# A change to a kernel

A Trainium2 kernel in raw Bass. Each change is traced through the code before it is run; then its result is given, and at the end why.

## The inputs

From the reference program:

~~~python
D_MODEL = 1024
BATCH = 1
SEQ = 256
DEPTH = 1
CTX_LEN = 256
GRID_W = 64
MIX_W = D_MODEL
F_W = MIX_W // 2
F_GROUPS = 4
F_GROUP_W = F_W // F_GROUPS
DN_W = MIX_W - F_W
DN_HEADS = 4
DK = DN_W // DN_HEADS
DV = DN_W // DN_HEADS
QK_W = DN_HEADS * DK
V_W = DN_HEADS * DV
CONV_CH = 2 * QK_W + V_W
W_IN = F_W + CONV_CH + V_W + 4 * DN_HEADS
CONV_K = 3
CHUNK = 64
N_GROUPS = 4
EXPERTS_PER_GROUP = 8
N_EXPERTS = N_GROUPS * EXPERTS_PER_GROUP
TOP_K = 2
D_EXPERT = D_MODEL // 2
MOE_BLOCK = 128
EPS = 1e-6
DEPTH_2 = 2
N_MEM = 256
ROPE_THETA = 500000.0
Q_BLOCK = 128
MLA_HEADS = 8
MLA_NOPE = 64
MLA_ROPE = 32
MLA_V = 64
MLA_Q_LORA = 384
MLA_KV_LORA = 256
SGU_GROUPS = 4
SGU_GROUP_DIM = 64
SGU_WIDTH = SGU_GROUPS * SGU_GROUP_DIM
SGU_CHUNK = 128
DIFF_HEADS = 4
DIFF_QK_DIM = 32
DIFF_V_DIM = 2 * DIFF_QK_DIM
DIFF_ROT = (2 * DIFF_QK_DIM) // 4 // 2
MIX_WIDTH = MLA_HEADS * MLA_V + SGU_WIDTH + DIFF_HEADS * DIFF_V_DIM
P_CQ = MLA_Q_LORA
P_CKV = MLA_KV_LORA
P_KR = MLA_ROPE
def setup_inputs(seed=0):
    out = dict(first_inputs(seed))
    for name, value in second_inputs(seed + 1).items():
        if name != "x":
            out[name + "_2"] = value
    return out
def setup_inputs(seed=0):
    import zlib
    import numpy as np
    out = dict(_drawn_inputs(seed))
    spreads = {}
    factors = {'c_ctx': 3.241,
     'b_mod': 3.002,
     'norm1_g': 4.751,
     'onorm_g': 5.153,
     'norm2_g': 4.104,
     'b_group': 34.559,
     'b_router': 6.402,
     'mla_cq_g_2': 8.0,
     'mla_ckv_g_2': 4.325,
     'diff_lam_k1_2': 3.22,
     'diff_lam_k2_2': 3.563,
     'ffn_conv_b_2': 5.746,
     'sgu_norm_g_2': 3.955,
     'sgu_b_s_2': 4.087,
     'diff_sub_g_2': 3.681}
    for name, (base, spread) in spreads.items():
        noise = np.random.default_rng([zlib.crc32(name.encode()), seed]).standard_normal(out[name].shape)
        drawn = base * np.exp(spread * noise) if base else spread * noise
        out[name] = jnp.asarray(drawn.astype(out[name].dtype))
    for name, factor in factors.items():
        out[name] = (out[name] * factor).astype(out[name].dtype)
    return out
~~~

## The kernel

This version passes the check below. Parts that the changes do not touch are left out, as marked.

~~~python
from contextlib import ExitStack
import concourse.bass as bass
from concourse import mybir
F32 = mybir.dt.float32
I32 = mybir.dt.int32
ALU = mybir.AluOpType
ACT = mybir.ActivationFunctionType
AX = mybir.AxisListType
P = 128
D = 1024
T = 256
TT = T // P
KC = D // P
EPS = 1e-6
H1 = 4
NEXP, NGRP, EPG = 32, 4, 8
# ... lines 17 to 19 left out
SLOT = 2048
SLOTS = 12
NEG = -1.0e30
BLK = 32
MLA_H, MLA_D, MLA_R = 8, 96, 32
# ... lines 25 to 27 left out
LAYERS = 2
SLOTN = 64
TSLOT = SLOTN // TT
PAIRS = NEXP // 2
FFN_PAIRS = DFF // 256
LATE = 9
UP_SUMS = 2 * (FFN_PAIRS - 1)
W_SUMS, SUMS_AT = UP_SUMS + 15 + FFN_PAIRS, {"win": 0, "mix": 5, "q": 8, "mem": 11, "ffn": 14}
# ... lines 36 to 44 stand in the diff
C_FIRST = 2 * P + 16 + N_FREQ
S_PRE = S_MOD_A + S_IN + S_MOD_B + S_OUT
# ... lines 47 to 56 stand in the diff
        out[name] = (at, n)
        at += n
# ... lines 59 to 69 left out
def constants():
    import numpy as np
    c = np.zeros((P, N_CST), np.float32)
    def put(name, a):
        o, n = CST[name]
        c[:, o:o + n] = np.asarray(a, np.float64).reshape(P, n)
# ... lines 76 to 90 left out
    put("invf", np.tile(np.concatenate([f1, f2]), (P, 1)))
    put("first4", np.tile(np.arange(4, 0, -1), (P, 1)))
    put("first8", np.tile(np.arange(8, 0, -1), (P, 1)))
    put("iota", np.tile(np.arange(TSLOT), (P, 1)))
    return c, np.ascontiguousarray(dft, np.float32)
def trunk_kernel(nc, stream, par_d, row_d, cst_d, dft_d, xc_d, mem_d, pos_d, sguw_d, out_d):
    ctx = ExitStack()
    with ctx:
# ... lines 99 to 102 left out
        ring = sb("ring", [P, SLOTS, SLOT])
# ... lines 104 to 106 left out
        xT = sb("xT", [P, KC, T])
# ... lines 108 to 110 left out
        arena = sb("arena", [P, 21504])
        extra = sb("extra", [P, 4096])
        ps = ctx.enter_context(nc.psum_tensor("ps", [P, 8, 512], F32))
        def view(t, at, *dims):
            n = 1
            for d in dims:
                n *= d
            v = t[:, at:at + n]
            if len(dims) == 2:
                v = v.rearrange("p (a b) -> p a b", a=dims[0])
            elif len(dims) == 3:
                v = v.rearrange("p (a b c) -> p a b c", a=dims[0], b=dims[1])
            return v
# ... lines 124 to 126 left out
        def PR(name, *dims):
            o, n = PAR[name]
            return view(par, o, *(dims or (n,)))
# ... lines 130 to 132 left out
        ident, ones = C("ident"), C("ones")
        sm_at = [0]
        def S(*dims):
            n = 1
            for d in dims:
                n *= d
            v = view(small, sm_at[0], *dims)
            sm_at[0] += n
            assert sm_at[0] <= 1600
            return v
        def bank(b, *dims):
            n = 1
            for d in dims:
                n *= d
            k = -(-n // 512)
            v = ps[:, b:b + k, :].rearrange("p a b -> p (a b)")[:, 0:n]
            if len(dims) == 2:
                v = v.rearrange("p (a b) -> p a b", a=dims[0])
            elif len(dims) == 3:
                v = v.rearrange("p (a b c) -> p a b c", a=dims[0], b=dims[1])
            return v
# ... lines 154 to 181 left out
        r1v = S(7, TT)
        comb, routed, rank_next = S(TT, 32), S(TT, 32), S(TT, 36)
        rank = rank_next[:, :, 0:32]
        load, rounds_f = S(32), S(4)
        graw = S(4, 16)
# ... lines 187 to 192 stand in the diff
        gate_w = [par[:, PAR["wgates"][0] + 16 * c:PAR["wgates"][0] + 16 * c + 32] for c in range(KC)]
        grow = A(18080, 2 * T)
# ... lines 195 to 241 left out
        sq = A(2048, KC, T)
# ... lines 243 to 253 left out
        memN = A(4608, KC, T)
        memsq = A(2048, KC, T)
        shB = A(9088, KC, P)
        memn0 = A(14208, KC, T)
        xslots = [extra[:, 0:SLOT], extra[:, SLOT:2 * SLOT], arena[:, 19456:19456 + SLOT]]
        kvw = A(0, KC, 2 * P)
        km0, vm0 = view(extra, 0, KC, T), view(extra, 2048, TT, D)
# ... lines 261 to 273 left out
        PTb = [A(at, TT, T) for at in (17728, 18240, 19264, 19776)]
        ot = A(18752, TT, 256)
# ... lines 276 to 282 stand in the diff
        ca = A(8704, 2, 4, T)
        f_all = [A(6656 + 512 * i, 2, T) for i in range(4)] + [A(10752 + 512 * i, 2, T) for i in range(2)] \
            + [view(extra, 512 * i, 2, T) for i in range(5)]
        f_sums = [view(extra, 2560 + 512 * i, 4, P) for i in range(3)]
# ... lines 287 to 298 left out
        v_step, a_step = sem("v_step"), sem("a_step")
# ... lines 300 to 319 left out
        gu_ps, sg_ok, hid_ok, moe_ps = sem("gu_ps"), sem("sg_ok"), sem("hid_ok"), sem("moe_ps")
# ... lines 321 to 326 left out
        kv_full, kv_ps, kv_ev = sem("kv_full"), sem("kv_ps"), sem("kv_ev")
        full_x = sem("slots_full_extra")
        full2 = [sem(f"slot_full_late{i}") for i in range(LATE)]
        late_ps, late_ev = sem("late_ps"), sem("late_ev")
        shB_ok, sh_ps = [sem("shift_" + n) for n in ("in", "ps")]
        xq_ok, xs_ps, xr_ok, xc_ok, hc_ok = [sem("norm_" + n) for n in ("sq", "sum", "root", "x", "h")]
        y_sum, yg_ok = sem("proj_y"), sem("proj_yg")
        xp_ok = sem("norm_pairs")
# ... lines 335 to 338 left out
        sc_ps, max_ok, exp_ok, p_ok, pt_ps, pt_ev, o2_ps, o2_ev = [
# ... lines 340 to 344 left out
        up_ps, tap_ok, conv2_ok, gelu_ok, f_ok, wsum_ok, cb_ok = [
            sem("ffn_" + n) for n in ("up", "tap", "conv", "gelu", "f", "sums", "joined")]
# ... lines 347 to 354 left out
        wq = [A(10752, 4, 4, P), A(2048, 4, 4, P)]
        def sums_at(l, part, n):
            return W_SUMS * l + SUMS_AT[part] + n
        def joins_at(l, part, n):
            return W_JOINS * l + JOINS_AT[part] + n
# ... lines 360 to 370 stand in the diff
            v = v.rearrange("p (k h q m) -> p h k q m", k=2, h=2, q=4)
            return v[:, 0, 0], v[:, 0, 1], v[:, 1, 0], v[:, 1, 1]
        def ffn_blocks(l, n):
            slot = ring[:, (BASE + ffn_slot(l, n) % LATE) % SLOTS, :]
# ... lines 375 to 384 left out
        def _(sp):
# ... lines 386 to 402 left out
            def quad_kv(g, done):
                if done is not None:
                    sp.wait_ge(kv_ps, done)
                sp.dma_start(kvw, stream[g + (S_PRE + S_MOE)]).then_inc(kv_full, 16)
            def pair_slots(js, at, freed):
                for j in js:
                    if freed is not None:
                        sp.wait_ge(free, freed + (S_PRE + j + 1 - SLOTS))
                    sp.dma_start(moe_slot(j), stream[at + (S_PRE + j)]).then_inc(full[(BASE + j) % SLOTS], 16)
            first, rest = range(XSLOTS), range(XSLOTS, SLOTS)
            sp.wait_ge(o_ps, 2)
            sp.dma_start(xslots[2], stream[S_PRE + 2]).then_inc(full_x, 16)
# ... lines 415 to 446 stand in the diff
                return ring[:, (BASE + j) % SLOTS, :]
            for j in range(LATE):
                sp.wait_ge(free, rounds * S_MOE + (S_PRE + j + 1 - SLOTS))
                sp.dma_start(late_slot(j), stream[S_LATE + j]).then_inc(full2[j], 16)
            with sp.Fori(0, n2 // LATE - 1) as r:
                for j in range(LATE):
                    sp.wait_ge(free2, r * LATE + (j + 1))
                    sp.dma_start(late_slot(j), stream[r * LATE + (S_LATE + LATE + j)]).then_inc(full2[j], 16)
            for m in range(n2 // LATE * LATE, n2):
                sp.wait_ge(free2, m - LATE + 1)
                sp.dma_start(late_slot(m % LATE), stream[S_LATE + m]).then_inc(full2[m % LATE], 16)
        def late_jobs():
            at, n = {}, KV_START
            for l in range(LAYERS):
# ... lines 461 to 467 stand in the diff
        LATE_JOBS = late_jobs()
        @block.gpsimd
        def _(pool):
            nc.gpsimd.memset(arena[:, 6144:12960], 0.0).then_inc(fill_ok, 1)
            def tt(out, a, b, op=ALU.mult):
                return nc.gpsimd.tensor_tensor(out, a, b, op)
            steps = [0]
            def link(ins):
                steps[0] += 1
                ins.then_inc(pl_step, 1)
                pool.wait_ge(pl_step, steps[0])
# ... lines 479 to 504 left out
            def mem_gain(dst, l):
                for c in range(KC):
                    i = nc.gpsimd.tensor_scalar(dst[:, c, :], memN[:, c, :], PR(f"mem_kv{l}")[:, c:c + 1], None, ALU.mult)
                i.then_inc(mem_ok, 1)
# ... lines 509 to 516 stand in the diff
                    i = tt(sq[:, 0:2, :], sq[:, 0:2, :], sq[:, c:c + 2, :], ALU.add)
                    if c == 2:
                        link(i)
                i.then_inc(xp_ok, 1)
            def ffn(l):
                def third(n):
                    j = ffn_slot(l, n)
                    pool.wait_ge(full2[j % LATE], 16 * (j // LATE + 1))
                    if n == 0:
                        pool.wait_ge(hc_ok, 24 * l + 24)
# ... lines 527 to 556 left out
            def link(ins):
                reached(mark(ins))
# ... lines 559 to 561 left out
            def signal(ins, s, wait=True):
                counts[s.name] = counts.get(s.name, 0) + 1
                ins.then_inc(s, 1)
                if wait:
                    eng.wait_ge(s, counts[s.name])
                return counts[s.name]
            return signal
        @block.tensor
        def _(pe):
# ... lines 571 to 574 left out
            def mm(out, lhsT, rhs, start=True, stop=True, inc=None, tr=False, skip=False):
                if tr:
                    i = nc.tensor.transpose(out, lhsT, rhs)
                else:
                    i = nc.tensor.matmul(out, lhsT, rhs, start=start, stop=stop, skip_group_check=skip)
                if inc is not None:
                    i.then_inc(inc, 1)
                elif pend[0]:
                    i.then_inc(free2 if late[0] else free, pend[0])
                    pend[0] = 0
                return i
            def arrive():
                n = pos[0]
                pos[0] += 1
                if late[0]:
                    pe.wait_ge(full2[n % LATE], 16 * (n // LATE + 1))
                    return BASE + n % LATE
                pe.wait_ge(full[pre_slot(n)], 16 * pre_turn(n))
                return pre_slot(n)
            def release():
                pend[0] += 1
# ... lines 596 to 980 left out
            def stats(c):
# ... lines 982 to 998 left out
                for t in range(TT):
                    mm(bank(3 + 2 * t, KC, P)[:, c, :], xm[:, c, t * P:t * P + P], ident, tr=True,
                       inc=tok_ps if c == KC - 1 else None)
# ... lines 1002 to 1027 left out
            def gather(k):
                for c in (2 * k, 2 * k + 1):
                    place = bank(gather_bank[k], 2, 4 * SLOTN)[:, c % 2, :].rearrange("p (e t n) -> p t e n", e=4, t=TT)
                    for t in range(TT):
                        mm(place[:, t], h2tok[:, t, c * P:c * P + P], sel[:, t].rearrange("p e n -> p (e n)"),
                           inc=g_ps if c % 2 and t else None)
            def scatter(t):
                for o in range(KC):
                    mm(bank(4 + o // 2, 2, T)[:, o % 2, t * P:t * P + P], ytok[:, t, o * P:o * P + P], selT[:, t, :],
                       False, False, skip=True)
            pe.wait_ge(sel_ok, 1)
            for k in range(4):
                if k == 3:
                    pe.wait_ge(hG_ok, 1)
# ... lines 1042 to 1050 stand in the diff
                    def at(k, c):
                        return r * (PAIRS * k) + i * (2 * k) + ((2 * i0 + q) * k + c)
                    def arrive_moe(j):
                        pos = (BASE + j) % SLOTS
                        if j >= XSLOTS:
                            pe.wait_ge(full[pos], at(16, 16 * (pre_fills(pos) + 1)))
                        elif first and q == 0:
                            pe.wait_ge(full_x, r * (16 * XSLOTS) + 16 * XSLOTS)
                            return xslots[j].rearrange("p (c n) -> p c n", c=KC)
                        else:
                            pe.wait_ge(full[pos], r * (16 * (PAIRS - 1)) + i * 32 + (16 * (2 * i0 + q) + 16 * pre_fills(pos)))
                        return ring[:, pos, :].rearrange("p (c n) -> p c n", c=KC)
                    def turn_hidden():
                        pe.wait_ge(hid_ok, at(1, 1))
                        for k in range(4):
                            mm(bank(2, 4, P)[:, k, :], hid[:, k * P:k * P + P], ident, tr=True,
                               inc=tr_ps if k == 3 else None)
                    for j in range(4):
# ... lines 1069 to 1071 left out
                        for c in range(KC):
                            if q == 0 and j == 0 and c % 2 == 0:
                                pe.wait_ge(hG_ok, quads(4, 1 + c // 2))
                            for e in range(2):
                                last = c == KC - 1
                                at_e = (2 * q + e) * SLOTN
                                mm(bank(2 + j % 2, 512)[e * SLOTN:e * SLOTN + SLOTN, j // 2 * T:j // 2 * T + T],
                                   hG[:, c, at_e:at_e + SLOTN], n[e][:, c, :], c == 0, last,
# ... lines 1080 to 1105 stand in the diff
                    else:
                        pe.wait_ge(sel_ok, quads(1, 2))
                        gather(0)
                        pe.wait_ge(selT_ok, quads(1, 2))
# ... lines 1110 to 1112 left out
                        pe.wait_ge(hG_ok, quads(4, 5))
                        gather(3)
                    pe.wait_ge(hidT_ok, at(1, 1))
                    for o in range(2):
                        n = [arrive_moe(8 + 2 * o + e).rearrange("p (k d) n -> p k (d n)", k=4) for e in range(2)]
                        if o and q:
                            pe.wait_ge(hG_ok, quads(4, 7))
# ... lines 1120 to 1124 left out
                        for e in range(2):
                            release()
# ... lines 1127 to 1136 stand in the diff
            for t in range(TT):
                scatter(t)
            pos[0] = 0
            late[0] = True
            mm(bank(0, 1), ident, ident[:, 0:1], inc=moe_ps)
            ljobs, kvn = [0], [0]
            def late_bank():
                j = ljobs[0]
                if j >= 2:
                    pe.wait_ge(late_ev, j - 1)
                ljobs[0] += 1
                return j % 2
            def late_a(s, half, mov, h_at=None, within=None):
                b = late_bank()
                for c in range(KC):
                    if within and c == 2:
                        within()
                    if h_at is not None:
                        pe.wait_ge(hc_ok, h_at + c + 1)
                    mm(bank(b, T), wA(s, c, half), mov[:, c, :], c == 0, c == KC - 1, late_ps if c == KC - 1 else None)
            def late_b(s, src, toks, lo, n, kc=KC, width=None, within=None):
                b = late_bank()
                for i, t in enumerate(toks):
                    for c in range(kc):
                        if within and c == 2:
                            within()
                        last = c == kc - 1
                        mm(bank(b, len(toks) * n)[:, i * n:i * n + n], src[:, c, t * P:t * P + P],
                           wB(s, c, lo, n, kc, width), c == 0, last,
                           late_ps if last and i == len(toks) - 1 else None)
            kv_slot, gains = [None], [0]
            def mem_kv(n, within=None):
                for _ in range(n):
                    j = kvn[0]
                    kvn[0] += 1
                    if j == 0:
                        pe.wait_ge(mem_ok, 4)
# ... lines 1174 to 1182 stand in the diff
                for c in (0, 1, 6, 7) if k in PAIRED else range(KC):
                    if k in PAIRED and c < 2:
                        pe.wait_ge(xp_ok, PAIRED.index(k) + 1)
                    else:
                        pe.wait_ge(xq_ok, 8 * k + c + 1)
                    mm(bank(3, T), ones, sq[:, c, :], c == 0, c == KC - 1, xs_ps if c == KC - 1 else None)
# ... lines 1189 to 1204 left out
            def out_proj(k, src, chunk_ready):
                l, o = (k - 2) // 6, (k - 2) % 6 // 2
                assert pos[0] == out_slot(l, o)
                for n in range(4):
# ... lines 1209 to 1213 left out
                    for half in range(2):
                        for c in range(KC):
                            if n == 0 and half == 0:
                                chunk_ready(c)
# ... lines 1218 to 1230 stand in the diff
                    mem_kv(KV_GAP[1])
                else:
                    sums(k)
                if second:
# ... lines 1235 to 1246 stand in the diff
                q0 = LATE_JOBS[f"q{l}"]
                assert pos[0] == win_slot(l)
                for k in range(3):
                    s = arrive()
# ... lines 1251 to 1279 left out
                def turn(k):
# ... lines 1281 to 1283 left out
                    if k < 2:
                        for c in range(2):
                            for t in range(TT):
                                mm(bank(b, 2, T)[:, c, t * P:t * P + P],
                                   dt_[:, t, k * 256 + c * P:k * 256 + c * P + P], ident, tr=True,
                                   inc=tq_ps if c and t else None)
# ... lines 1290 to 1419 left out
                def heads_ready(c):
                    if c == 0:
# ... lines 1422 to 1432 stand in the diff
                    else:
                        if k:
# ... lines 1435 to 1455 left out
                def up_first():
                    ahead = l + 1 == LAYERS
# ... lines 1458 to 1460 left out
                    for w in range(2):
                        s = arrive()
                        for half in range(2):
                            for c in range(KC):
                                last = c == KC - 1
# ... lines 1466 to 1525 left out
        def _(act):
# ... lines 1527 to 1553 left out
            def root(dst, src, n):
                return A_(dst, src, ACT.Sqrt, scale=1.0 / n, bias=EPS)
# ... lines 1556 to 1782 left out
            act.wait_ge(moe_ps, 1)
            root(rs[:, T:2 * T], bank(3, T), D).then_inc(root_ok, 1)
            for c in range(KC):
                act.wait_ge(proj_ev, 22 + c)
                A_(sq[:, c, :], xT[:, c, :], ACT.Square).then_inc(sq_ok, 1)
            act.wait_ge(ss_ps, 2)
            root(rst, bank(7, TT), D).then_inc(root_ok, 1)
            act.wait_ge(gate_v, 4)
            for t in range(TT):
                act.wait_ge(tok_ps, t + 1)
                A_(h2tok[:, t, :], bank(3 + 2 * t, D), ACT.Copy, scale=rst[:, t:t + 1]).then_inc(norm_ok, 1)
            act.wait_ge(gate_v, 5)
            A_(r4a, r4a, ACT.Exp)
# ... lines 1796 to 1822 stand in the diff
                ljobs[0] += 1
                return (ljobs[0] - 1) % 2
            def late_out(dst, src, fn=ACT.Copy):
                A_(dst, src, fn).then_inc(late_ev, 1)
            def evac_kv(n):
                for _ in range(n):
                    j = kvn[0]
# ... lines 1830 to 1839 stand in the diff
                act.wait_ge(xs_ps, k + 1)
                root(rs[:, 0:T], bank(3, T), D).then_inc(xr_ok, 1)
            def y_squares(m, y, g):
                A_(warm, C("ones")[:, 0:1], ACT.Sqrt)
                if m % 3 == 2:
                    for p in range(4):
                        act.wait_ge(cb_ok, joins_at(m // 3, "down", p + 1))
                        A_(sq[:, 2 * p:2 * p + 2, :], ffn_out.rearrange("p (h q) t -> p q h t", h=2)[:, p], ACT.Square)\
                            .then_inc(xq_ok, 2)
# ... lines 1849 to 1852 left out
                for n in range(4):
# ... lines 1854 to 1859 left out
                    A_(sq[:, 2 * n:2 * n + 2, :], out, ACT.Square).then_inc(xq_ok, 2)
# ... lines 1861 to 1891 stand in the diff
                x0 = 16 + 24 * l
                act.dma_start(sguw, sguw_d[l]).then_inc(ld_sgu, 16)
                for j in (0, 1, 4):
                    b = late_take()
# ... lines 1896 to 1898 left out
                act.wait_ge(late_ev, ljobs[0] - 1)
                act.wait_ge(cb_ok, joins_at(l, "win", 1))
                A_(sq[:, 0:5, :], cv, ACT.Square).then_inc(cq_ok, 1)
                act.wait_ge(cs_ps, l + 1)
                root(rs[:, 0:T], bank(3, T), 384)
                root(rs[:, T:2 * T], bank(3, 2 * T)[:, T:2 * T], 256).then_inc(sm_ok, 1)
# ... lines 1905 to 1907 left out
                root(st8b, st8b, 64).then_inc(sm_ok, 1)
                b = late_take()
                late_out(zt[:, :, 0:T], bank(b, TT, T), ACT.Gelu_apprx_tanh)
                def turned_in(k):
# ... lines 1912 to 1915 left out
                    else:
                        dst = (QT if k < 6 else KT)[0:MLA_D, 2 * ((k - 2) % 4):2 * ((k - 2) % 4) + 2, :]
                        A_(dst, src[0:MLA_D], ACT.Copy).then_inc(tq_ev, 1)
# ... lines 1919 to 1929 stand in the diff
                    act.wait_ge(pt_ps, g + 1)
# ... lines 1931 to 1974 left out
                root(st8, st8, 64).then_inc(sm_ok, 1)
                exps(4)
                for u in range(4, 12):
# ... lines 1978 to 1980 left out
                    if u in (6, 9):
                        b = late_take()
                        late_out(cat[:, 4 + 2 * (u // 8):6 + 2 * (u // 8), :], bank(b, 2, T))
                    if u > 4 and u % 2 == 0:
# ... lines 1985 to 1996 stand in the diff
                evac_qm(3)
# ... lines 1998 to 2008 left out
                for i in range(FFN_PAIRS):
# ... lines 2010 to 2017 left out
                    for k in range(4):
# ... lines 2019 to 2021 left out
                        a = A_(ca[:, q, k, :], cb[:, q, k, :] if i else bank(2 + k // 2, 2, T)[:, k % 2, :], ACT.Identity,
                               bias=PR(f"fbias{l}")[:, ch:ch + 1], scale=PR(f"fconv{l}", 3, 44)[:, 1, ch:ch + 1])
# ... lines 2024 to 2036 left out
        def _(dve):
# ... lines 2038 to 2040 left out
            MUL, ADD, SUB, MAX = ALU.mult, ALU.add, ALU.subtract, ALU.max
            def tt(out, a, b, op=MUL):
                return V.tensor_tensor(out, a, b, op)
            def ts(out, a, s1, op0, s2=None, op1=None):
                return V.tensor_scalar(out, a, s1, s2, op0, op1) if op1 is not None else V.tensor_scalar(out, a, s1, None, op0)
# ... lines 2046 to 2349 left out
            def quad(v, at):
                return v[:, :, at].unsqueeze(3).to_broadcast([P, TT, 4, TSLOT])
# ... lines 2352 to 2382 left out
                    def quads(k, c):
                        return r * (PAIRS // 2 * k) + i * k + c
# ... lines 2385 to 2420 left out
            def scaled(dst, k, g, done):
                x_rstd(k)
                for c in range(KC):
                    stt(dst[:, c, :], xT[:, c, :], g[:, c:c + 1], rs[:, 0:T], MUL, MUL).then_inc(done, 1)
# ... lines 2425 to 2438 left out
            for l in range(LAYERS):
# ... lines 2440 to 2448 left out
                def weight_sums(n, to):
                    dve.wait_ge(full2[n % LATE], 16 * (n // LATE + 1))
                    a11, a12, a21, a22 = blocks(ring[:, (BASE + n % LATE) % SLOTS, :])
                    link(tt(to[:, 0], a21, a22, ADD))
                    tt(to[:, 2], a11, a21, SUB)
                    link(tt(to[:, 1], to[:, 0], a11, SUB))
                    tt(to[:, 3], a12, to[:, 1], SUB).then_inc(wsum_ok, 1)
# ... lines 2456 to 2532 left out
                def gating():
# ... lines 2534 to 2539 left out
                    signal(i, ob_ok)
                    dve.wait_ge(late_ev, e0 + 6)
                    signal(tt(ob, ob, zt[:, :, 0:256]), ot_ok)
                def maxima(u):
# ... lines 2544 to 2552 stand in the diff
                    n = 4 if u < 4 else 2
                    link(V.reciprocal(rinv[:, q, 0:n], rsum[:, q, 0:n]))
# ... lines 2555 to 2592 left out
                def out_sums(v, o):
                    for n in range(2):
                        if n == 0:
                            token_sums(v)
                        weight_sums(out_slot(l, o) + n + 1, ws[n])
                    for n in range(2):
# ... lines 2599 to 2612 stand in the diff
                        join((6, 0)[u - 12], halves(qm[:, 2 * u - 22, :]), halves(qm[:, 2 * u - 21, :]), u % 2)
# ... lines 2614 to 2619 left out
                if l + 1 == LAYERS:
                    dve.wait_ge(up_ps, (UP_SUMS + 1) * l + 1)
                    tt(bank(2, 2, T), bank(2, 2, T), over(rs[:, 0:T], [P, 2, T])).then_inc(hc_ok, 1)
# ... lines 2623 to 2636 left out
                def slot_sums(n):
# ... lines 2638 to 2640 left out
                    if n >= UP_SUMS:
                        i = n - UP_SUMS
                        dve.wait_ge(f_ok, FFN_PAIRS * l + i + 1)
                        v, to = f_all[i], f_sums[i % 3]
# ... lines 2645 to 2651 left out
                    to = wf[n % 3]
# ... lines 2653 to 2677 left out
def kernel(**inputs):
# ... lines 2679 to 2683 left out
    at = [0]
    def put(t):
        stream[at[0]:at[0] + t.shape[0], :, :t.shape[2]] = t
        at[0] += t.shape[0]
# ... lines 2688 to 2693 left out
    for i in range(PAIRS):
        pair = slice(2 * i, 2 * i + 2)
        g, u = [np.stack([tiles(w, 256) for w in a[n][0, pair]], 1) for n in ("w_gate", "w_up")]
        put(np.stack([g, u], 1).reshape(8, P, SLOT))
        put(np.stack([tiles(w, 512) for w in a["w_down"][0, pair]], 1).reshape(4, P, SLOT))
# ... lines 2699 to 2704 stand in the diff
        wp[:, :672] = w[:, :672]
        wp[:, 768:] = w[:, 672:]
        win = tiles(wp, 256)
        put(win[[0, 1, 2, 5, 6, 7, 4, 3]])
# ... lines 2709 to 2726 stand in the diff
    def set_par(name, v):
# ... lines 2728 to 2776 left out
~~~

## The check

Each version is built for the chip and then run in the instruction-level simulator with its race detector on. The run must end, and the outputs must be finite and agree with the reference within bounds. A version can fail by a data race, a semaphore race, a deadlock, NaN or inf, wrong values, a read of memory that it has not written, or a refusal by the build. The simulator fills memory that was never written with NaN and refuses most reads of bytes that still belong to an earlier tile.

## Change 1, to the kernel above

~~~diff
--- before.py
+++ after.py
@@ -36,9 +36,8 @@
 W_JOINS, JOINS_AT = UP_SUMS + 14, {"win": 0, "mix": 4, "q": 6, "mem": 8, "ffn": 10, "down": 10 + UP_SUMS}
 Y_SUMS, Y_AT = 18, {"win": 0, "mix": 4, "q": 8, "mem": 10, "ffn": 14}
 QUADS = PAIRS // 2
-KV_QUADS, XSLOTS = 6, 3
-KV_AT = QUADS - KV_QUADS
-KV_START, KV_GAP = 2 * KV_AT, (1, 2, 1)
+XSLOTS = 3
+KV_START, KV_MIX, KV_GAP = 4, 2, (1, 2, 1)
 S_MOD_A, S_MOD_B, S_IN, S_OUT = 8, 16, 10, 4
 S_EXP = 6
 PAIRED = [k for k in range(2, 1 + 6 * LAYERS) if k % 2 == 0 or k < 6 * LAYERS - 2]
@@ -47,10 +46,10 @@
 BASE = 4
 N_FIRST = 9 * KC + 16 * KC + 9 * 12
 S_MOE = S_EXP * NEXP
-S_KV = KV_QUADS
+S_KV = QUADS
 S_LAYER = 8 + 2 + 1 + 4 + 4 + 4 + 3 * FFN_PAIRS
 S_LATE = S_PRE + S_MOE + S_KV
-S_ALL = S_LATE + KV_AT + 8 + LAYERS * S_LAYER
+S_ALL = S_LATE + 8 + LAYERS * S_LAYER
 def offsets(sizes):
     at, out = 0, {}
     for name, n in sizes:
@@ -187,6 +186,7 @@
         mx, nmx, rsum, rinv = S(2, 4), S(2, 4), S(2, 4), S(2, 4)
         lam_p, lam_s, nlam = S(2, 32), S(4), S(2)
         st8, st8b = S(8), S(8)
+        rt, rts, nrt = S(TT), S(TT), S(TT)
         def A(at, *dims):
             return view(arena, at, *dims)
         ctxT = A(0, KC, T)
@@ -276,7 +276,7 @@
         dqT, dkT = A(2048, 2, T), A(2560, 2, T)
         ob = A(8192, TT, 256)
         sguw = A(3584, 4, P)
-        memn, km = [view(ring[:, (BASE + LATE + n) % SLOTS, :], 0, KC, T) for n in range(2)]
+        km = view(ring[:, (BASE + LATE + 1) % SLOTS, :], 0, KC, T)
         vm = view(ring[:, (BASE + LATE + 2) % SLOTS, :], 0, TT, D)
         qm = A(12800, KC, T)
         cat2, yb2 = A(8704, KC, T), A(6656, KC, T)
@@ -360,11 +360,11 @@
         def y_at(l, part, n):
             return Y_SUMS * l + Y_AT[part] + n
         def win_slot(l):
-            return KV_START // 2 + (S_LAYER + 6) * l
+            return KV_START // 2 + (S_LAYER + 5) * l
         def out_slot(l, k):
-            return win_slot(l) + (11, 21)[k]
+            return win_slot(l) + (11, 20)[k]
         def up_slot(l, i):
-            return win_slot(l) + 25 + 2 * (l == 0) + 2 * i
+            return win_slot(l) + 24 + 2 * (l == 0) + 2 * i
         def ffn_slot(l, n):
             return up_slot(l, 1) + n
         def down_blocks(v):
@@ -415,32 +415,27 @@
             pair_slots(range(XSLOTS, SLOTS - BASE), 0, None)
             pair_slots(first, SLOTS, None)
             pair_slots(range(SLOTS - BASE, SLOTS), 0, 0)
-            pair_slots(rest, SLOTS, SLOTS)
-            for p in range(2, 2 * KV_AT):
-                pair_slots(range(SLOTS), p * SLOTS, p * SLOTS)
             sp.wait_ge(norm_ok, 8)
             quad_kv(0, None)
-            for p in range(2 * KV_AT, 2 * KV_AT + 2):
-                pair_slots(range(SLOTS), p * SLOTS, p * SLOTS)
-            with sp.Fori(0, KV_QUADS - 1) as i:
+            pair_slots(rest, SLOTS, SLOTS)
+            with sp.Fori(0, QUADS - 1) as i:
                 quad_kv(i + 1, i * 2 + 2)
-                for p in range(2 * KV_AT + 2, 2 * KV_AT + 4):
+                for p in (2, 3):
                     pair_slots(range(SLOTS), i * (2 * SLOTS) + p * SLOTS, i * (2 * SLOTS) + p * SLOTS)
             sp.wait_ge(rounds_ok, 1)
             rounds = sp.value_load(rounds_i[0:1, 0:1], min_val=1, max_val=T // SLOTN)
             with sp.If(rounds > 1):
                 with sp.Fori(1, rounds) as r:
-                    sp.wait_ge(kv_ev, r * (2 * KV_QUADS))
+                    sp.wait_ge(kv_ev, r * (2 * QUADS))
                     for j in first:
                         sp.dma_start(xslots[j], stream[S_PRE + j]).then_inc(full_x, 16)
                     pair_slots(rest, 0, r * S_MOE)
                     pair_slots(first, SLOTS, r * S_MOE)
+                    quad_kv(0, r * (2 * QUADS))
                     pair_slots(rest, SLOTS, r * S_MOE + SLOTS)
-                    for p in range(2, 2 * KV_AT):
-                        pair_slots(range(SLOTS), p * SLOTS, r * S_MOE + p * SLOTS)
-                    with sp.Fori(0, KV_QUADS) as i:
-                        quad_kv(i, r * (2 * KV_QUADS) + i * 2)
-                        for p in range(2 * KV_AT, 2 * KV_AT + 2):
+                    with sp.Fori(0, QUADS - 1) as i:
+                        quad_kv(i + 1, r * (2 * QUADS) + i * 2 + 2)
+                        for p in (2, 3):
                             pair_slots(range(SLOTS), i * (2 * SLOTS) + p * SLOTS, r * S_MOE + i * (2 * SLOTS) + p * SLOTS)
             n2 = S_ALL - S_LATE
             def late_slot(j):
@@ -461,7 +456,7 @@
                 at[f"in{l}"] = n
                 at[f"uq{l}"] = n + 6
                 at[f"ukv{l}"] = n + 10
-                n += 14 + 2 + sum(KV_GAP)
+                n += 14 + 2 + KV_MIX
                 at[f"q{l}"] = n
                 n += 4 + (2 * sum(KV_GAP) if l == 0 else 0)
             return at
@@ -509,8 +504,7 @@
             pool.wait_ge(mem_ok, 2)
             pool.wait_ge(sel_ok, 1)
             mem_gain(memn0, 0)
-            pool.wait_ge(moe_ps, 2)
-            mem_gain(memn, 1)
+            mem_gain(memN, 1)
             def pair_sums(k):
                 for c in (2, 4):
                     pool.wait_ge(xq_ok, 8 * k + c + 2)
@@ -1042,9 +1036,7 @@
                 gather(k)
             pe.wait_ge(rounds_ok, 1)
             rounds = pe.value_load(rounds_i[0:1, 0:1], min_val=1, max_val=T // SLOTN)
-            def quad(r, i, i0=0, kv=False, first=False):
-                def kvs(k, c):
-                    return r * (KV_QUADS * k) + i * k + c
+            def quad(r, i, i0, first=False):
                 def quads(k, c):
                     return r * (QUADS * k) + i * k + (i0 * k + c)
                 for q in range(2):
@@ -1080,26 +1072,24 @@
                                    gu_ps if last and e and j == 3 else None)
                         for e in range(2):
                             release()
-                        if kv and q == 0 and j == 1:
+                        if q == 0 and j == 1:
                             pe.wait_ge(mem_ok, 3)
-                            pe.wait_ge(kv_full, kvs(16, 16))
+                            pe.wait_ge(kv_full, quads(16, 16))
                             for c in range(KC):
                                 mm(bank(0, T), kvw[:, c, 0:P], memn0[:, c, :], c == 0, c == KC - 1,
                                    kv_ps if c == KC - 1 else None)
                     if q == 0:
-                        if kv:
-                            for t in range(TT):
-                                for c in range(KC):
-                                    last = c == KC - 1
-                                    mm(bank(1, TT, P)[:, t, :], memn0[:, c, t * P:t * P + P], kvw[:, c, P:2 * P], c == 0,
-                                       last, kv_ps if last and t else None)
+                        for t in range(TT):
+                            for c in range(KC):
+                                last = c == KC - 1
+                                mm(bank(1, TT, P)[:, t, :], memn0[:, c, t * P:t * P + P], kvw[:, c, P:2 * P], c == 0,
+                                   last, kv_ps if last and t else None)
                         pe.wait_ge(selT_ok, quads(1, 1))
                         scatter(0)
                         turn_hidden()
                         scatter(1)
                         pe.wait_ge(swt_ok, quads(1, 1))
-                        if kv:
-                            pe.wait_ge(kv_ev, kvs(2, 2))
+                        pe.wait_ge(kv_ev, quads(2, 2))
                         for t in range(TT):
                             mm(bank(1, T)[:, t * P:t * P + P], selw[:, t].rearrange("p e n -> p (e n)"), ident, tr=True,
                                inc=selw_ps if t else None)
@@ -1127,10 +1117,9 @@
                 mm(bank(1, 1), ident, ident[:, 0:1])
                 assert not pend[0]
             with pe.Fori(0, rounds) as r:
-                for k in range(KV_AT):
-                    quad(r, 0, k, first=k == 0)
-                with pe.Fori(0, KV_QUADS) as i:
-                    quad(r, i, KV_AT, True)
+                quad(r, 0, 0, True)
+                with pe.Fori(0, QUADS - 1) as i:
+                    quad(r, i, 1)
             pe.wait_ge(ylow_ok, rounds * PAIRS + 1)
             pe.wait_ge(yhigh_ok, rounds * PAIRS + 1)
             pe.wait_ge(selT_ok, rounds * (PAIRS // 2) + 1)
@@ -1174,9 +1163,9 @@
                     if j % 2 == 0:
                         kv_slot[0] = arrive()
                     if j < 8:
-                        late_a(kv_slot[0], j % 2, memn, None, within)
+                        late_a(kv_slot[0], j % 2, memN, None, within)
                     else:
-                        late_b(kv_slot[0], memn, (j % 2,), 0, T, within=within)
+                        late_b(kv_slot[0], memN, (j % 2,), 0, T, within=within)
                     if j % 2:
                         release()
             def sums(k):
@@ -1218,13 +1207,15 @@
                             mm(bank(4 + n, 2, T)[:, half, :], wA(s, c, half), src[:, c, :], c == 0, c == KC - 1,
                                y_sum if half and c == KC - 1 else None)
                     release()
-            def mem_first(j):
-                if j % 2 == 0:
-                    kv_slot[0] = arrive()
-                    late_a(kv_slot[0], 0, memn0)
-                else:
-                    late_b(kv_slot[0], memn0, range(TT), P, P)
-                    release()
+            def token_squares(k):
+                for c in (0, 1, 6, 7):
+                    if c < 2:
+                        pe.wait_ge(xp_ok, PAIRED.index(k) + 1)
+                    else:
+                        pe.wait_ge(xq_ok, 8 * k + c + 1)
+                    for t in range(TT):
+                        mm(bank(3, TT)[:, t:t + 1], sq[:, c, t * P:t * P + P], ones[:, 0:1], c == 0 and t == 0, False,
+                           skip=True, inc=xs_ps if c == KC - 1 and t else None)
             def gap(k, fill, second=True):
                 if fill:
                     mem_kv(KV_GAP[0], within=lambda: sums(k))
@@ -1235,12 +1226,11 @@
                     sums(k + 1)
                 if fill:
                     mem_kv(KV_GAP[2])
-            mem_first(0)
+            mem_kv(1)
             sums(0)
-            mem_first(1)
+            mem_kv(1)
             sums(1)
-            for j in range(2, KV_START):
-                mem_first(j)
+            mem_kv(KV_START - 2)
             for l in range(LAYERS):
                 n0 = 1 + 6 * l
                 h0 = 24 * l
@@ -1422,11 +1412,14 @@
                         pe.wait_ge(o2_ev, 12 * l + 8)
                         pe.wait_ge(late_ev, ljobs[0])
                 out_proj(n0 + 1, cat, heads_ready)
-                gap(n0 + 1, True)
+                mem_kv(1, within=lambda: sums(n0 + 1))
+                mem_kv(KV_MIX - 1)
                 assert ljobs[0] == q0
                 for k in range(4):
                     s = arrive()
                     if k in (1, 2):
+                        if k == 1:
+                            token_squares(n0 + 2)
                         if k == 2:
                             pe.wait_ge(late_ev, ljobs[0])
                         seven((6, 0)[k - 1], s, h, hs2, wq[k - 1], sums_at(l, "q", k + 1), y_sum)
@@ -1796,27 +1789,25 @@
             A_(r1v[:, 2], r1v[:, 2], ACT.Exp).then_inc(gate_a, 1)
             act.wait_ge(rounds_ok, 1)
             rounds = act.value_load(rounds_i[0:1, 0:1], min_val=1, max_val=T // SLOTN)
-            def quad(r, i, i0, kv):
-                def kvs(k, c):
-                    return r * (KV_QUADS * k) + i * k + c
+            def quad(r, i):
+                def quads(k, c):
+                    return r * (QUADS * k) + i * k + c
                 for q in range(2):
                     def at(k, c):
-                        return r * (PAIRS * k) + i * (2 * k) + ((2 * i0 + q) * k + c)
-                    if kv and q == 0:
-                        act.wait_ge(kv_ps, kvs(2, 1))
+                        return r * (PAIRS * k) + i * (2 * k) + (q * k + c)
+                    if q == 0:
+                        act.wait_ge(kv_ps, quads(2, 1))
                         A_(km0[:, bass.ds(i, 1), :], bank(0, 1, T), ACT.Copy).then_inc(kv_ev, 1)
                     act.wait_ge(gu_ps, at(1, 1))
                     A_(sg, bank(2, 512), ACT.Silu).then_inc(sg_ok, 1)
-                    if kv and q == 0:
-                        act.wait_ge(kv_ps, kvs(2, 2))
+                    if q == 0:
+                        act.wait_ge(kv_ps, quads(2, 2))
                         A_(vm0[:, :, bass.ds(i * P, P)], bank(1, TT, P), ACT.Copy).then_inc(kv_ev, 1)
                     act.wait_ge(tr_ps, at(1, 1))
                     A_(hidT, bank(2, 4, P), ACT.Copy).then_inc(hidT_ok, 1)
             with act.Fori(0, rounds) as r:
-                with act.Fori(0, KV_AT) as i:
-                    quad(r, i, 0, False)
-                with act.Fori(0, KV_QUADS) as i:
-                    quad(r, i, KV_AT, True)
+                with act.Fori(0, QUADS) as i:
+                    quad(r, i)
             ljobs, kvn = [0], [0]
             def late_take():
                 act.wait_ge(late_ps, ljobs[0] + 1)
@@ -1830,10 +1821,12 @@
                     kvn[0] += 1
                     b = late_take()
                     late_out(km[:, j, :] if j < 8 else vm[:, j % 2, (j // 2 - 4) * T:(j // 2 - 3) * T], bank(b, T))
-            def x_squares(x_at, g=None):
-                for c in range(KC):
+            def x_squares(x_at, g=None, cs=range(KC), to=None):
+                for c in cs:
                     act.wait_ge(xc_ok, x_at + c + 1)
-                    if g is not None:
+                    if to is not None:
+                        nc.scalar.mul(to[:, c, :], xT[:, c, :], g[:, c:c + 1]).then_inc(hc_ok, 1)
+                    elif g is not None:
                         nc.scalar.mul(xg[:, c, :], xT[:, c, :], g[:, c:c + 1])
                     A_(sq[:, c, :], xT[:, c, :], ACT.Square).then_inc(xq_ok, 1)
             def x_root(k):
@@ -1861,31 +1854,26 @@
                     for c in (2 * n, 2 * n + 1):
                         i = nc.scalar.mul(y[:, c, :], out[:, c % 2, :], g[:, c:c + 1])
                     i.then_inc(yg_ok, 1)
-            def evac_first(j):
-                b = late_take()
-                if j % 2 == 0:
-                    late_out(km0[:, KV_QUADS + j // 2, :], bank(b, T))
-                else:
-                    at = (KV_QUADS + j // 2) * P
-                    late_out(vm0[:, :, at:at + P], bank(b, TT, P))
             def gap(k, x_at, fill, ahead=None):
                 x_root(k)
                 if fill:
-                    evac_kv(KV_GAP[0] + 1)
-                x_squares(x_at, ahead)
+                    evac_kv(KV_GAP[0])
+                x_squares(x_at, ahead, range(5))
+                if fill:
+                    evac_kv(1)
+                x_squares(x_at, ahead, range(5, KC))
                 if fill:
                     evac_kv(KV_GAP[1] - 1)
                 x_root(k + 1)
                 if fill:
                     evac_kv(KV_GAP[2])
             x_squares(0)
-            evac_first(0)
+            evac_kv(1)
             x_root(0)
-            evac_first(1)
+            evac_kv(1)
             x_squares(8)
             x_root(1)
-            for j in range(2, KV_START):
-                evac_first(j)
+            evac_kv(KV_START - 2)
             for l in range(LAYERS):
                 n0 = 1 + 6 * l
                 g0 = 16 * l
@@ -1919,11 +1907,11 @@
                 def exps(u):
                     g, q = g0 + u, u % 2
                     act.wait_ge(max_ok, g + 1)
-                    scale = (32 if u < 4 else MLA_D if u < 12 else 256) ** -0.5
+                    scale = (32 if u < 4 else MLA_D) ** -0.5
                     for k in range(4 if u < 4 else 2):
                         b = 6 - 2 * q + k // 2 if u < 4 else 4 + u % 4
                         i = A_(Pb[2 * (k // 2) + q][:, k % 2, :], bank(b, TT, T)[:, k % 2, :], ACT.Exp,
-                               bias=nmx[:, q, k:k + 1], scale=scale, accum_out=rsum[:, q, k:k + 1])
+                               bias=nmx[:, q, k:k + 1], scale=scale if u < 12 else rts[:, k:k + 1], accum_out=rsum[:, q, k:k + 1])
                     i.then_inc(exp_ok, 1)
                 def turned(u):
                     g, q = g0 + u, u % 2
@@ -1985,12 +1973,17 @@
                         outs(u - 2)
                 outs(10)
                 y_squares(3 * l, yb, PR(f"mix_post{l}"))
-                gap(n0 + 1, x0, True)
+                x_root(n0 + 1)
+                evac_kv(1)
+                x_squares(x0, PR(f"mem_pre{l}"), to=h)
+                evac_kv(KV_MIX - 1)
                 def evac_qm(k):
                     for j in (2 * k, 2 * k + 1):
                         b = late_take()
                         late_out(qm[:, j, :], bank(b, T))
                 evac_qm(0)
+                act.wait_ge(xs_ps, n0 + 3)
+                root(rt, bank(3, TT), D).then_inc(xr_ok, 1)
                 exps(12)
                 exps(13)
                 turned(12)
@@ -2544,9 +2537,12 @@
                     g, q = g0 + u, u % 2
                     dve.wait_ge(sc_ps, g + 1)
                     n = 4 if u < 4 else 2
-                    scale = (32 if u < 4 else MLA_D if u < 12 else 256) ** -0.5
+                    scale = (32 if u < 4 else MLA_D) ** -0.5
                     link(V.tensor_reduce(mx[:, q, 0:n], bank(6 - 2 * q if u < 4 else 4 + u % 4, n, T), axis=AX.X, op=MAX))
-                    signal(ts(nmx[:, q, 0:n], mx[:, q, 0:n], -scale, MUL), max_ok, False)
+                    if u < 12:
+                        signal(ts(nmx[:, q, 0:n], mx[:, q, 0:n], -scale, MUL), max_ok, False)
+                    else:
+                        signal(tt(nmx[:, q, 0:n], mx[:, q, 0:n], nrt), max_ok, False)
                 def normalize(u):
                     g, q = g0 + u, u % 2
                     dve.wait_ge(exp_ok, g + 1)
@@ -2599,14 +2595,17 @@
                         dve.wait_ge(y_sum, y_at(l, ("mix", "mem")[o], n + 2))
                         join((5, 2)[n], halves(cb[:, 0, 2 * n, :]), halves(cb[:, 0, 2 * n + 1, :]), n)
                 dve.wait_ge(o2_ev, 12 * l + 8)
-                dve.wait_ge(late_ev, LATE_JOBS[f"q{l}"] - sum(KV_GAP))
+                dve.wait_ge(late_ev, LATE_JOBS[f"q{l}"] - KV_MIX)
                 out_sums(cat, 0)
                 add_scaled(yb, n0 + 1, 3 * l)
-                scaled(h, n0 + 2, PR(f"mem_pre{l}"), hc_ok)
                 dve.wait_ge(hc_ok, 24 * l + 16)
                 token_sums(h, hs2)
-                for k in (1, 2):
-                    weight_sums(out_slot(l, 1) - 4 + k, wq[k - 1])
+                weight_sums(out_slot(l, 1) - 3, wq[0])
+                dve.wait_ge(xr_ok, n0 + 3)
+                link(V.reciprocal(rt, rt))
+                ts(rts, rt, 256 ** -0.5, MUL)
+                link(ts(nrt, rt, -256 ** -0.5, MUL))
+                weight_sums(out_slot(l, 1) - 2, wq[1])
                 for u in range(12, 16):
                     if u < 14:
                         dve.wait_ge(y_sum, y_at(l, "q", u - 11))
@@ -2699,6 +2698,7 @@
     first, kv = a["mem_w_kv_2"]
     put(tiles(np.stack([first[:, :D].reshape(D, QUADS, P), first[:, D:].reshape(D, QUADS, P)], 2).reshape(D, 2 * D), 256))
     kv = tiles(kv, 256)
+    put(kv[0:2])
     for l in range(LAYERS):
         w = a["w_in_2"][l]
         wp = np.zeros((D, 2048), np.float32)
@@ -2709,18 +2709,18 @@
         put(tiles(a["mla_w_uq_2"][l], 384))
         put(tiles(a["mla_w_ukv_2"][l], 1024))
         put(tiles(a["w_mix_out_2"][l], 256))
-        put(kv[6 * l:6 * l + 2])
+        put(kv[(2, 7)[l]:(3, 8)[l]])
         put(tiles(a["mem_w_q_2"][l], 256))
         put(tiles(a["mem_w_o_2"][l], 256))
         if l == 0:
-            put(kv[2:4])
+            put(kv[3:5])
         up, down = tiles(a["ffn_w_up_2"][l], 256), a["ffn_w_down_2"][l]
         down = down.reshape(FFN_PAIRS, 2, P, D).transpose(0, 2, 1, 3).reshape(FFN_PAIRS, P, 2 * D)
         for i in range(FFN_PAIRS):
             put(np.stack([up[i], up[FFN_PAIRS + i]]))
         put(down)
         if l == 0:
-            put(kv[4:6])
+            put(kv[5:7])
     assert at[0] == S_ALL
     par = np.zeros((P, N_PAR), np.float32)
     row = np.zeros((P, N_ROW), np.float32)
~~~

### Trace

1. The diff, hunk by hunk.
 - Constants: `KV_QUADS`, `KV_AT` go; `KV_START, KV_MIX = 4, 2`; `S_KV = QUADS` (8); `S_ALL` loses `KV_AT`.
 - New `rt, rts, nrt` in `small` (6 floats).
 - `memn` (ring slot 1) goes; `km` stays in ring slot 2.
 - `win_slot`, `out_slot`, `up_slot` shift.
 - SP: first-layer key/value loads run in all 8 quads.
 - `late_jobs` uses `KV_MIX`.
 - Pool: the second gain is written in place into `memN`, without `moe_ps`.
 - PE: every quad does kv in banks 0 and 1; `mem_first` becomes `mem_kv`; `token_squares` writes bank 3.
 - ACT: quad loop over 8, `x_squares(to=h)`, root into `rt`, `rts` as Exp scale.
 - DVE: `nrt` for the maxima, `scaled(h…)` removed, `wq` sums split.
 - Host: `kv` slices.

2. Do the stream counts agree? kv slots: `kv[0:2]`, `kv[2:3]`, `kv[3:5]`, `kv[5:7]`, `kv[7:8]`, 8 in all, each once and ascending. Layer 0 then holds S_LAYER + 1 + 2 + 2, matching `(S_LAYER + 5) * l`. The mix output starts at 11, takes 4, kv 1, q 4, so memory output starts at 20; up at 24, plus 2 for l == 0. Jobs: 4 + 2 + 4 + 4 + 2 = 16, what `km` (8) and `vm` (8) need. `out_slot(l, 1) - 3` and `- 2` are q slots 1 and 2, as `- 4 + k` was. Consistent.

3. Is a load wait circular? SP issues `quad_kv(0, None)` after `norm_ok` 8, then pair 1's rest. Pair 0 is already queued. Loop i=0 waits `kv_ps` 2, which PE reaches in pair 0; then pairs 2 and 3 load. i=3 waits 8 (quad 3), then loads pairs 8 and 9. i=6 waits 14, then pairs 14 and 15. Round r: `quad_kv(0, r * 16)` is met by the previous round; `kv_full` is 128 per round, as in `quads(16, 16)`. No cycle.

4. Does kv in quad 0 overwrite the extra slots? `km0` and `vm0` share `extra` with `xslots[0]` and `[1]`. Slots 0, 1 and 2 are the first three weights, and the kv key matmuls sit after `j == 1`; the slot-index line is left out, but two per `j` (`n[e]`) puts all three before it. TensorE matmuls complete in program order, so ACT's `kv_ps` wait puts its write after those reads. The next round's reload waits `kv_ev, r * (2 * QUADS)`. Closed on that ordering.

5. Banks 0 and 1 in quad 0: could a gather still be unread there? `pe.wait_ge(hG_ok, quads(4, 1 + c // 2))` reaches 4 at c=6, j=0, before kv. `selw` in bank 1 waits `kv_ev, quads(2, 2)`. ACT's order kv, gu, kv, tr follows PE's order. Fine.

6. `kvw` is arena 0..2048, now loaded earlier, after `norm_ok` 8 but no longer after the waits of pairs 1 to 3. Who held those bytes last is on left-out lines; the printed wait guards the end of normalization, and nothing printed contradicts it. `memn0` is gained on `sel_ok` 1 as before, and `mem_ok` 3 guards the PE read.

7. `memN` in place: Pool reads it for `memn0` first, then multiplies it elementwise; each core stays on its own partitions. PE waits `mem_ok` 4. Nothing then needs the removed `moe_ps` wait: `pair_sums` has `xq_ok`. The new demand is that arena 4608..6656 survives until layer 1's last `mem_kv`. Printed late buffers: `sq` and `wq[1]` 2048..4096, `sguw` 3584..4096, `yb2` and `f_all` from 6656, `ob` 8192, `cat2` 8704, `wq[0]` 10752, `qm` 12800. None overlaps. The places of `h`, `hs2`, `cb`, `zt` and others are left out, so this stays an open risk.

8. `km` in ring slot 2 is now written from the first late job. The late DMAs use (4+j)%12 for j 0..8: slots 4..11 and 0. The last expert reads of slot 2 come before the late matmul that raises `late_ps`, which ACT waits for. Free as far as printed.

9. `token_squares`: sq tokens stationary, ones column moving, output [128,1] at columns 0 and 1. Only c=0, t=0 starts, clearing the bank's bits; t=1's first write finds its bit clear and overwrites, which the Trainium skill's PSUM page gives for a matmul without the first flag. Later c adds. c in 0, 1, 6, 7 uses the Pool-folded sums, and n0+2 (3 and 9) lies in `PAIRED`. `xs_ps` rises once, to n0+3. Bank 3's previous reader, `x_root(n0+1)`, precedes the squares on ACT, and the squares gate `xp_ok` and `xq_ok`.

10. `wq[1]` shares bytes with `sq`. Does DVE write it while PE reads the squares? DVE does `dve.wait_ge(xr_ok, n0 + 3)` before `weight_sums(out_slot(l, 1) - 2, wq[1])`; that increment follows ACT's root, hence all the square matmuls. The split sum order exists for this. PE's k=1 `seven` needs only `wq[0]`, issued before the wait, and `token_squares` precedes it, so no deadlock.

11. `hc_ok` now has ACT raising 24l+9..16. The earlier DVE increments precede `xc_ok`, which ACT awaits; the later ones follow `dve.wait_ge(hc_ok, 24 * l + 16)`. Each value has one origin. Writing `h` before the rstd happens after `out_proj` has ended, since `xc_ok` follows the norm of its result.

12. Numbers: h is x·g, so scores lack the token's rstd. Tokens lie on partitions and k picks the tile, so `rts[:, k:k+1]` supplies rstd/16 and `nmx = mx * nrt` the matching bias; rstd is positive, so the maximum holds. `link` sits on the reciprocal and on `nrt`; `rts` is issued before `nrt`, whose completion is awaited, and ACT reads it after `max_ok`. A per-partition pointer scale is legal. `gap` on ACT evacuates 1+1+1+1 = 4 against PE's 1+2+1; the mix has 1+1 against 1+1. Balanced.

13. Weighing: counts, waits and aliases close wherever printed. The riskiest new access is PE's long-lived read of `memN` at 4608..6656; no printed late buffer touches it, and `mem_ok` 4 orders its write. A hidden buffer there would give wrong values or a race. The `kvw` load is next. The forecast is a pass, with that reserve.

Verdict before the run: it passes the check (chance of passing: 70 in 100).

### Result

The version passed the check. It also gave the right result on a Trainium2 chip.

## Why change 1 passed

A near version failed with a data race:

~~~text
RaceCondition: Single-core race (core 0)
WRITE(arena) without proper synchronization with prior op READ(arena) which is PE instruction #3515, but this WRITE is only synchronized with PE instructions through #3488.
Prior Instruction I-4053 :  PE Matmult wait:S[norm_pairs]>=2 out=[dt.float32@ps_set+1536:[[4096, 128], [1, 1]]] in=[dt.float32@cst_set+128:[[852, 128], [1, 1]], dt.float32@arena_set+2304:[[21504, 128], [1, 128]]] start_tensor_calc=False stop_tensor_calc=False tile_size=(128, 128) tile_position=(0, 0) 
[cut]
~~~

From that version to this one:

~~~diff
--- before.py
+++ after.py
@@ -2601,10 +2601,10 @@
                 dve.wait_ge(hc_ok, 24 * l + 16)
                 token_sums(h, hs2)
-                for k in (1, 2):
-                    weight_sums(out_slot(l, 1) - 4 + k, wq[k - 1])
+                weight_sums(out_slot(l, 1) - 3, wq[0])
                 dve.wait_ge(xr_ok, n0 + 3)
                 link(V.reciprocal(rt, rt))
                 ts(rts, rt, 256 ** -0.5, MUL)
                 link(ts(nrt, rt, -256 ** -0.5, MUL))
+                weight_sums(out_slot(l, 1) - 2, wq[1])
                 for u in range(12, 16):
                     if u < 14:
~~~

The easiest place to break is arena columns 2048 to 4096 (fp32 elements of each partition), which `sq` and `wq[1]` share. `token_squares` makes PE read chunks 0, 1, 6 and 7 of `sq`, and DVE then writes weight sums into `wq[1]`.

The near version ran both `weight_sums` calls of the loop before `dve.wait_ge(xr_ok, n0 + 3)`. Its message names the earlier access: a PE read at arena+2304, which is `sq` chunk 1 with t = 0 (2048 + 256), into bank 3 column 0 (ps+1536), waiting for `norm_pairs` 2, which is `PAIRED.index(3) + 1` in layer 0. The writer is cut from the message. It is likely DVE's write of `to[:, 0]` of `wq[1]`, 2048 to 2560, which covers those bytes; PE #3515 lay beyond #3488, the last one it was ordered with.

In the passing version `weight_sums(out_slot(l, 1) - 2, wq[1])` comes after that wait. `xr_ok` reaches n0 + 3 from ACT's root of `rt`, which waited for `xs_ps` n0 + 3, raised by the last square matmul. PE matmuls complete in program order (the Trainium skill's TensorE page), so every read of `sq` is over.

The trace in hindsight. The forecast was right. Step 10 decided it: it asked whether DVE writes `wq[1]` while PE reads the squares, closed it with `dve.wait_ge(xr_ok, n0 + 3)`, and said the split exists for this, which the near run bears out. Recounted for layer 0, `xs_ps` and `xr_ok` both stand at 4 = n0 + 3 after three earlier sums.



Steps 4, 6, 7 and 8 rested partly on left-out lines: the slot index, the earlier holder of `kvw`, and the places of `h`, `hs2`, `cb` and `zt`. The pass settles the open reserve on `memN` and `kvw` for these inputs; the chip run gave right values too.

To carry over. When a change adds a matmul reading a scratch buffer that another engine later reuses under a second name, check that the reuse is issued after a wait whose increment follows that matmul's last read.
